# A change to a kernel

A Trainium2 kernel in Tile for eight cores. Each change is traced through the code before it is run; then its result is given, and at the end why.

## The inputs

From the reference program:

~~~python
D_MODEL = 1024
BATCH = 1
SEQ = 512
DEPTH = 2
HEAD_DIM = 64
GRID_W = 64
RMS_EPS = 1e-6
NEG = -1e30
A_PATTERNS = ((128, 1), (512, 4), (2048, 16))
A_GROUPS = 3
A_HEADS = 4
A_W = A_GROUPS * A_HEADS * HEAD_DIM
A_OUT = A_HEADS * HEAD_DIM
B_HEADS = 8
B_W = B_HEADS * HEAD_DIM
B_WIN_ROWS = 8
B_WIN_COLS = 16
B_QCOLS = 16
B_KCOLS = 32
C_Q_HEADS = 8
C_KV_HEADS = 2
C_QW = C_Q_HEADS * HEAD_DIM
C_KVW = C_KV_HEADS * HEAD_DIM
C_QBLOCK = 128
ROPE_THETA = 10000.0
ROPE_AXIS_DIM = HEAD_DIM // 2
T5_BUCKETS = 32
T5_MAX_DIST = 1024
N_BRANCH = 3
GATE_W = N_BRANCH * D_MODEL
IN_SIZES = (A_W, A_W, A_W, B_W, B_W, B_W, C_QW, C_KVW, C_KVW, GATE_W)
IN_W = sum(IN_SIZES)
D_FF = math.ceil(8 * D_MODEL / 3 / 256) * 256
kernel_name = "hybrid_dilated_natten_gqa_gated_encoder"
_drawn_inputs = setup_float32
def setup_float32(seed: int = 0) -> dict:
    key = jax.random.key(0)
    ks = jax.random.split(key, 14)
    f32 = jnp.float32
    nrm = lambda k, shape, s: jax.random.normal(k, shape, f32) * s
    return {
        "x": nrm(ks[0], (BATCH, SEQ, D_MODEL), 1.0),
        "rel_bias_table": nrm(ks[1], (T5_BUCKETS, A_GROUPS * A_HEADS), 0.3),
        "norm1": 1.0 + nrm(ks[2], (DEPTH, D_MODEL), 0.05),
        "w_in": nrm(ks[3], (DEPTH, D_MODEL, IN_W), D_MODEL ** -0.5),
        "qk_gain": 1.0 + nrm(ks[4], (DEPTH, 6, HEAD_DIM), 0.05),
        "nat_rpb": nrm(ks[5], (DEPTH, B_HEADS, 2 * B_WIN_ROWS - 1, 2 * B_WIN_COLS - 1), 0.3),
        "w_br_a": nrm(ks[6], (DEPTH, A_OUT, D_MODEL), A_OUT ** -0.5),
        "w_br_b": nrm(ks[7], (DEPTH, B_W, D_MODEL), B_W ** -0.5),
        "w_br_c": nrm(ks[8], (DEPTH, C_QW, D_MODEL), C_QW ** -0.5),
        "w_o": nrm(ks[9], (DEPTH, D_MODEL, D_MODEL), D_MODEL ** -0.5),
        "norm2": 1.0 + nrm(ks[10], (DEPTH, D_MODEL), 0.05),
        "w_up": nrm(ks[11], (DEPTH, D_MODEL, 2 * D_FF), D_MODEL ** -0.5),
        "w_down": nrm(ks[12], (DEPTH, D_FF, D_MODEL), D_FF ** -0.5),
    }
def setup_float32(seed=0):
    import zlib
    import numpy as np
    out = dict(_drawn_inputs(seed))
    spreads = {}
    factors = {'norm1': 3.735, 'qk_gain': 4.637}
    for name, (base, spread) in spreads.items():
        noise = np.random.default_rng([zlib.crc32(name.encode()), seed]).standard_normal(out[name].shape)
        drawn = base * np.exp(spread * noise) if base else spread * noise
        out[name] = __import__('jax').numpy.asarray(drawn.astype(out[name].dtype))
    for name, factor in factors.items():
        out[name] = (out[name] * factor).astype(out[name].dtype)
    return out
def setup_inputs():
    return {k: jnp.asarray(v).astype(jnp.bfloat16) for k, v in setup_float32(0).items()}
~~~

## The kernel

This version passes the check below. Parts that the changes do not touch are left out, as marked.

~~~python
import math
import ml_dtypes
import numpy as np
import concourse.bass as bass
from concourse import mybir
BF = mybir.dt.bfloat16
F16 = mybir.dt.float16
F32 = mybir.dt.float32
I32 = mybir.dt.int32
AF = mybir.ActivationFunctionType
ALU = mybir.AluOpType
AX = mybir.AxisListType
# ... lines 13 to 15 left out
S, D, L = 512, 1024, 2
# ... lines 17 to 48 left out
def _bmask():
    m = np.zeros((128, 4, 48), np.float32)
    for x in range(128):
        q = 127 - x
        u, a = q // 64, q % 8
        for h in range(2):
            for m2 in range(2):
                qc = 32 * m2 + 4 * a + 2 * h + u
                c0 = min(max(qc - 8, 0), 48)
                for w in range(48):
                    kc = 16 * m2 + w
                    m[x, 2 * h + m2, w] = 0.0 if c0 <= kc < c0 + 16 else NEG
# ... lines 61 to 79 left out
def kernel(tc, ins, outs):
# ... lines 81 to 109 left out
    def after(a, b, dep=nosync):
        tc.add_manual_dep(a.ins, b.ins.name, dep, reason="order")
    with tc.sbuf_pool(name="cst", bufs=1) as cst, \
            tc.sbuf_pool(name="wts", bufs=1) as wts, \
            tc.sbuf_pool(name="gat", bufs=1) as gat, \
            tc.sbuf_pool(name="wk", bufs=1) as wk, \
            tc.sbuf_pool(name="rot", bufs=2) as rp, \
# ... lines 117 to 129 left out
        def st_tile():
            return pst.tile([128, S], F32, name="st")
# ... lines 132 to 147 left out
        identf = load_const(c_identf, [128, 128], F32, "identf", nc.scalar)
# ... lines 149 to 155 left out
        def load_wq(l, wq, blocks):
            for i in blocks:
                nc.sync.dma_start(out=wq[:, :, 64 * i:64 * i + 64], in_=wq_src[l][:, :, bass.ds(WQ_OFF[i], 64)])
# ... lines 159 to 193 left out
        W = {}
# ... lines 195 to 197 left out
        wq0 = wts.tile([128, 8, 960], BF, name="wq")
        W["wq"] = wq0
# ... lines 200 to 238 left out
        gnof = cst.tile([128, 2, L], F32, name="gnof")
        gC = cst.tile([128, L], F32, name="gC")
        xres0 = wk.tile([128, S], F32, name="xres0")
        def prep_gains(last_evac):
            t = nc.vector.tensor_copy(qkf[:], qkg[:])
            after(t, last_evac)
            nc.vector.tensor_scalar(qkf[:, :, 0::2], qkf[:, :, 0::2], 0.125, None, op0=ALU.mult)
            nc.vector.tensor_tensor(qkf[:, :, 2:3], qkf[:, :, 2:3], qkf[:, :, 3:4], ALU.mult)
            nc.vector.tensor_copy(gC[0:64], qkf[0:64, :, 4])
            nc.vector.tensor_copy(gC[64:128], qkf[64:128, :, 5])
        def prep_bias_A():
            for i in range(3):
                pf = st_tile()
# ... lines 252 to 260 left out
            for l in range(L):
                for h in range(2):
                    for m2 in range(2):
                        w0 = 18 - 2 * h - 16 * m2
                        nc.gpsimd.tensor_tensor(
                            bB[:, l, 2 * h + m2], tB[:, l, w0:w0 + 48],
                            bmask[:, 2 * h + m2, :].unsqueeze(2).broadcast_to([128, 48, 8]), ALU.add)
        def prep_residual():
# ... lines 269 to 272 left out
            nc.vector.tensor_copy(gnof[:], gno[:])
        ones_b = cst.tile([128, 128], BF, name="ones_b")
        nc.vector.memset(ones_b[:], 1.0)
        ones_f = cst.tile([128, 128], F32, name="ones_f")
        nc.vector.memset(ones_f[:], 1.0)
        mhalf = cst.tile([128, 4], F32, name="mhalf")
        nc.vector.memset(mhalf[:], -0.5)
        gnf = cst.tile([128, 8], F32, name="gnf")
        nc.vector.tensor_copy(gnf[:], gn[:])
        xg0 = gat.tile([128, 8, S], F16, name="xg")
        ms = wk.tile([128, 4], F32, name="ms")
        sqj = carve(1024)
        for k in range(8):
            pt = (pst if k % 2 else pss).tile([128, S], BF, name="st" if k % 2 else "s")
            for j in range(4):
                nc.tensor.transpose(pt[:, 128 * j:128 * j + 128], xt[:, j, 128 * k:128 * k + 128], ident[:])
            if k % 2:
                act_evac = nc.scalar.activation(xg0[:, k, :], pt[:], AF.Copy, scale=gnf[:, k:k + 1])
            else:
                last_evac = nc.vector.tensor_scalar(xg0[:, k, :], pt[:], gnf[:, k:k + 1], None, op0=ALU.mult)
        pl = nc.scalar.preload_act_table_set("natural_log_exp_and_others")
        for j in range(4):
# ... lines 295 to 310 stand in the diff
        v12 = wk.tile([128, 2, 2, 128], F16, name="v12")
        for t in (vC, v0, vB, v12):
            nc.gpsimd.memset(t[:], 1.0)
        def half(ap, h):
            return ap[:, 256 * h:256 * h + 256]
        class Rstd:
            def __init__(self, ms_ap, rb, h):
                self.rb, self.h = rb, h
                self.m = rp.tile([128, 2], F32, name="rs_m")
                nc.vector.tensor_scalar(self.m[:], ms_ap, 1.0 / D, EPS, op0=ALU.mult, op1=ALU.add)
                self.y = rp.tile([128, 2], F32, name="rs_y")
# ... lines 322 to 328 stand in the diff
                nc.scalar.copy(half(self.rb, self.h), pb[:, 0:256])
        def ss_total(ssG, h):
            mst = rp.tile([128, 2], F32, name="mst")
            nc.vector.tensor_reduce(mst[:], ssG[:, :, 2 * h:2 * h + 2].rearrange("p r j -> p j r"), axis=AX.X, op=ALU.add)
            return mst[:]
        def natpar(ap):
            return ap.rearrange("p (s q i) -> p q s i", s=2, q=2)
        def proj(p, wq, xg, i, h):
            for k in range(8):
                t = nc.tensor.matmul(half(p, h), lhsT=wq[:, k, 128 * i:128 * i + 128], rhs=half(xg[:, k, :], h),
                                     start=k == 0, stop=k == 7)
            return t
        def layer_head(wq, xg, pending):
            ps = [mm_tile() for _ in range(3)]
            proj(ps[0], wq, xg, 0, 0)
            if pending:
                pending()
            proj(ps[1], wq, xg, 1, 0)
            t = proj(ps[2], wq, xg, 2, 0)
            return ps, t
        def layer(l, head, xg, Rs, rb, xres, W, last, G):
            wq = W["wq"]
            pC, pB, pA = head
            proj(pC, wq, xg, 0, 1)
            rs = [Rs[0](), None]
            rs[0].spread()
            proj(pB, wq, xg, 1, 1)
            rs[1] = Rs[1]()
            epsD = r1.tile([128, 4, 128], BF, name="epsD")
            for u in range(4):
                nc.vector.tensor_scalar(epsD[:, u, :], ident[:], rs[u // 2].m[:, u % 2:u % 2 + 1], EPS, op0=ALU.mult, op1=ALU.mult)
            epsf = epsD[:].rearrange("p j t -> p (j t)")
            def square(ps):
# ... lines 362 to 368 stand in the diff
                    for h in range(2):
                        nc.tensor.matmul(pn[:, 256 * h:256 * h + 256], lhsT=ones_b[:],
                                         rhs=natpar(epsf)[:, bass.ds(par, 1), :, :],
# ... lines 372 to 380 stand in the diff
                nc.vector.scalar_tensor_tensor(
                    out=dst, in0=ps, scalar=qkf[lo:lo + 64, l, gi:gi + 1], in1=r, op0=ALU.mult, op1=ALU.mult)
            sqC = square(pC[:])
            pg = r1.tile([128, S], F16, name="pg")
            nc.scalar.activation(pg[:], pC[:], AF.Copy, scale=gC[:, l:l + 1])
# ... lines 386 to 392 stand in the diff
            nc.vector.tensor_tensor(t1[:], prot[:], sinT[:], ALU.mult)
            nc.vector.tensor_tensor(t1[:], t1[:], t2[:], ALU.add)
            nc.vector.tensor_tensor(qaC[0:64, :], t1[0:64, :], r[0:64, :], ALU.mult)
            nc.vector.tensor_tensor(kaC[0:64, :], t1[64:128, :], r[64:128, :], ALU.mult)
            rs[1].spread()
            if l == 0:
                prep_bias_A()
# ... lines 400 to 436 stand in the diff
                      r[64:128, :].rearrange("p (u i) -> p u i", u=4), 1, 1)
            def transpose_v():
                pv = pst.tile([128, S], F16, name="st")
                for j in range(4):
                    nc.tensor.transpose(pv[:, 128 * j:128 * j + 128], vt[:, 128 * j:128 * j + 128], identh[:])
                pvv = pv[:].rearrange("p (j e d) -> p e j d", j=4, e=2)
                nc.vector.tensor_copy(vB[:, :, 0:64], pvv[:, 1])
                nc.scalar.copy(v0[:, :, 0:64], pvv[:, 0])
            def norm_A12():
                r = norm_factor(square(pA12[:]), True)
                for g in range(2):
                    lo = 64 * g
                    apply(qaA[0:64, 1 + g, :], pA12[lo:lo + 64, 0:256], r[lo:lo + 64, 0:256], g, 0)
                    apply(kaA12[0:64, g, :], pA12[lo:lo + 64, 256:512], r[lo:lo + 64, 256:512], g, 1)
            def proj_v12():
                p = mm_tile()
                for s in range(2):
                    for k in range(8):
                        nc.tensor.matmul(p[:, 128 * s:128 * s + 128], lhsT=xg[:, k, bass.ds((2 * s + par) * 128, 128)],
                                         rhs=wq[:, k, 832:960], start=k == 0, stop=k == 7)
                for s in range(2):
                    nc.vector.tensor_scalar(v12[:, s, :, 0:64],
                                            p[:, 128 * s:128 * s + 128].rearrange("p (a d) -> p a d", a=2),
                                            rs[s].y[:, bass.ds(par, 1)], None, op0=ALU.mult)
            def prep_next():
                prep_residual()
# ... lines 463 to 470 stand in the diff
                if key not in outs_:
                    outs_[key] = mm_tile()
                return outs_[key]
            def recip(po, cols):
                rd = rp.tile([64, 256], F32, name="rd")
                nc.scalar.activation(rd[:, 0:cols], po[64:128, 0:cols], AF.Ln)
                lastact.append(nc.scalar.activation(rd[:, 0:cols], rd[:, 0:cols], AF.Exp, scale=-1.0))
                return rd
            def put_row(nm, st, dst):
                nc.tensor.matmul(st[64:65, 0:128], lhsT=nm[:], rhs=identh[:], start=True, stop=True)
                src = st[64:65, 0:128]
                if len(dst.shape) == 3:
                    src = src.unsqueeze(1).broadcast_to([1, 3, 128])
                nc.vector.tensor_copy(dst, src)
            class TileC:
                def __init__(self, u):
# ... lines 487 to 493 stand in the diff
                    self.st = st_tile()
                    put_row(self.nm, self.st, qaC[64:65, self.qs])
                def ST(self):
                    for j in range(4):
                        nc.tensor.matmul(self.st[:, 128 * j:128 * j + 128], lhsT=kaC[:, 128 * j:128 * j + 128],
                                         rhs=qaC[:, self.qs], start=True, stop=True)
                    self.e = rp.tile([128, S], F16, name="e")
                    nc.scalar.activation(self.e[:], self.st[:], AF.Exp)
                def PV(self):
                    h, uu = self.u // 2, self.u % 2
                    po = out_tile(("C", h))
                    for j in range(4):
                        nc.tensor.matmul(po[:, 128 * uu:128 * uu + 128], lhsT=vC[:, j, :], rhs=self.e[:, 128 * j:128 * j + 128],
                                         start=j == 0, stop=j == 3)
                    if uu:
                        rd = recip(po, 256)
                        pay = rp.tile([64, 256], F16, name="payC")
                        nc.vector.tensor_tensor(pay[:], po[0:64, 0:256], rd[:], ALU.mult)
                        G["send"](("C", h), half_of(oC, h), pay[:], "R (p j) f -> S (R p) j f", {"j": 4})
            class TileB:
                def __init__(self, h, m2):
                    self.h, self.m2 = h, m2
                    self.q0 = 256 * h + 128 * m2
                    self.b = bB[:, l, 2 * h + m2]
                    self.parts = [(1, 0, 8), (0, 0, 6), (2, 6, 8)] if m2 == 0 else [(2, 0, 8), (3, 2, 8), (1, 0, 2)]
                def S(self):
# ... lines 520 to 527 stand in the diff
                    self.st = st_tile()
                    put_row(self.nm, self.st, qaB[64:65, self.q0:self.q0 + 128])
                def ST(self):
                    o = 0
                    self.cols = []
                    av = anti[:].rearrange("p (q a) -> p q a", a=8)
                    qv = qaB[:, self.q0:self.q0 + 128].rearrange("p (q a) -> p q a", a=8)
                    for j, a0, a1 in self.parts:
                        n = 16 * (a1 - a0)
                        wj = 16 * (j - self.m2)
                        dst = self.st[:, o:o + n]
                        nc.tensor.matmul(dst, lhsT=self.b[:, wj:wj + 16, :].rearrange("p w r -> p (w r)"),
                                         rhs=av[:, :, a0:a1], start=True, stop=False)
                        nc.tensor.matmul(dst, lhsT=kaB[:, 128 * j:128 * j + 128], rhs=qv[:, :, a0:a1],
                                         start=False, stop=True)
                        self.cols.append((j, a0, a1, o, n))
                        o += n
                    self.e = rp.tile([128, S], F16, name="e")
                    nc.scalar.activation(self.e[:, 0:o], self.st[:, 0:o], AF.Exp)
                def PV(self):
                    po = out_tile(("B", self.h))
                    pov = po[:, 128 * self.m2:128 * self.m2 + 128].rearrange("p (q a) -> p q a", a=8)
                    for i, (j, a0, a1, o, n) in enumerate(self.cols):
                        nc.tensor.matmul(pov[:, :, a0:a1], lhsT=vB[:, j, :], rhs=self.e[:, o:o + n],
                                         start=i == 0, stop=i == 2)
                    if self.m2:
                        rd = recip(po, 256)
                        pay = rp.tile([64, 256], F16, name="payB")
                        pv_ = pay[:].rearrange("p (q m a) -> p q m a", m=2, a=8)
                        for m in range(2):
                            sl = slice(128 * m, 128 * m + 128)
                            nc.vector.tensor_tensor(pv_[:, :, m, :], po[0:64, sl].rearrange("p (q a) -> p q a", a=8),
                                                    rd[:, sl].rearrange("p (q a) -> p q a", a=8), ALU.mult)
                        G["send"](("B", self.h), half_of(oB, self.h), pay[:], "R (p j) f -> S (R p) j f", {"j": 4})
            class TileA:
                i0 = [0, 16, 48, 64]
                def __init__(self, s):
                    self.s, self.qs = s, slice(128 * s, 128 * s + 128)
                def S(self):
# ... lines 567 to 576 stand in the diff
                    nc.vector.tensor_reduce(m2[:, 1:2], s1[:, 0:256], axis=AX.X, op=ALU.max)
                    self.nm = rp.tile([128, 1], F16, name="nm")
                    nc.vector.tensor_reduce(self.nm[:], m2[:], axis=AX.X, op=ALU.max, negate=True)
                def row(self):
                    self.st = st_tile()
                    put_row(self.nm, self.st, qaA[64:65, :, self.qs])
                def ST(self):
                    s, qs, st, i0 = self.s, self.qs, self.st, self.i0
                    for kt in range(4):
                        o = 64 * kt
                        nc.tensor.matmul(st[:, o:o + 64], lhsT=ba0[:, s, 128 * kt:128 * kt + 128], rhs=anti[:, i0[kt]:i0[kt] + 64],
                                         start=True, stop=False)
                        nc.tensor.matmul(st[:, o:o + 64], lhsT=kaA0[:, 128 * kt:128 * kt + 128],
                                         rhs=qaA[:, 0, 128 * s + i0[kt]:128 * s + i0[kt] + 64], start=False, stop=True)
                    for g in range(2):
                        o = 256 + 128 * g
                        nc.tensor.matmul(st[:, o:o + 128], lhsT=ba12[:, g, :], rhs=anti[:], start=True, stop=False)
                        nc.tensor.matmul(st[:, o:o + 128], lhsT=kaA12[:, g, qs], rhs=qaA[:, 1 + g, qs], start=False, stop=True)
                    self.e = rp.tile([128, S], F16, name="e")
                    nc.scalar.activation(self.e[:], st[:], AF.Exp)
                def PV(self):
                    s, i0, e = self.s, self.i0, self.e
                    po = out_tile(("A", s))
                    for g in range(2):
                        o = 256 + 128 * g
                        nc.tensor.matmul(po[:, 0:128], lhsT=v12[:, s, g, :], rhs=e[:, o:o + 128], start=g == 0, stop=False)
                    for kt in range(4):
                        o = 64 * kt
                        nc.tensor.matmul(po[:, i0[kt]:i0[kt] + 64], lhsT=v0[:, kt, :], rhs=e[:, o:o + 64],
                                         start=False, stop=kt == 3)
                    rd = recip(po, 128)
                    pay = rp.tile([64, 128], F16, name="payA")
                    nc.vector.tensor_tensor(pay[:], po[0:64, 0:128], rd[:, 0:128], ALU.mult)
                    G["send"](("A", s), G["oA"][:, :, s, :], pay[:], "R p f -> S p R f", None)
            oC, oB, oA = G["oC"], G["oB"], G["oA"]
            def half_of(t, h):
                return t[:, :, 256 * h:256 * h + 256]
            sig = {}
            def gate_pieces(h):
                sg = r1.tile([128, 3, 256], F16, name=f"sig{h}")
                sig[h] = sg
                st_ = {}
                def sigmoid(p, b0, nb):
                    z = rp.tile([128, 2, 256], F32, name="z")
# ... lines 621 to 627 stand in the diff
                def piece(b, kk):
                    def f():
                        key = "bc" if b else "a"
                        if key not in st_:
                            st_[key] = mm_tile()
                        p = half(st_[key], max(b - 1, 0))
                        for k in range(4 * kk, 4 * kk + 4):
                            nc.tensor.matmul(p, lhsT=W["wg"][:, k, b, :], rhs=half(xg[:, k, :], h), start=k == 0, stop=k == 7)
                        if b == 1 and kk == 1:
                            sigmoid(st_["bc"], 1, 2)
                        if b == 0 and kk == 1:
                            sigmoid(st_["a"], 0, 1)
                    return f
                return [piece(b, kk) for b in (2, 1, 0) for kk in range(2)]
            mrg = {}
            def br_BC(h):
                G["wait"](("C", h), half_of(oC, h))
                p = mm_tile()
                for j in range(4):
                    nc.tensor.matmul(half(p, 1), lhsT=W["wC"][:, j, :], rhs=half(oC[:, j, :], h), start=j == 0, stop=j == 3)
                G["wait"](("B", h), half_of(oB, h))
                for j in range(4):
                    nc.tensor.matmul(half(p, 0), lhsT=W["wB"][:, j, :], rhs=half(oB[:, j, :], h), start=j == 0, stop=j == 3)
                t = rp.tile([128, 2, 256], F16, name="mac")
                nc.vector.tensor_tensor(t[:], p[:].rearrange("p (b t) -> p b t", b=2), sig[h][:, 1:3, :], ALU.mult)
                m_ = rp.tile([128, 256], F16, name="macs")
                nc.vector.tensor_tensor(m_[:], t[:, 0, :], t[:, 1, :], ALU.add)
                mrg[h] = m_
            def br_A(h):
                G["wait"](("A", h), oA[:, :, h, :])
                p = mm_tile()
                for p_ in range(2):
                    for hd in range(4):
                        nc.tensor.matmul(p[:, 128 * p_:128 * p_ + 128], lhsT=W["wa"][:, hd, :], rhs=oA[:, 2 * hd + p_, h, :],
                                         start=hd == 0, stop=hd == 3)
                ma = rp.tile([128, 256], F16, name="ma")
                nc.vector.tensor_tensor(ma[:], p[:, 0:256], sig[h][:, 0, :], ALU.mult)
                m_ = rp.tile([128, 256], F16, name="mrg")
                nc.vector.tensor_tensor(m_[:], ma[:], mrg[h][:], ALU.add)
                G["send"](("M", h), half_of(G["mG"], h), m_[:], "R (p j) f -> S (R p) j f", {"j": 8})
            x1 = wk.tile([128, S], F32, name="x1")
            def send_x(key, h, p, gain, prev_g, prev, xnew, xdst, ssdst):
                hs = slice(256 * h, 256 * h + 256)
                xb = rp.tile([128, 256], F16, name="xb")
                nc.vector.scalar_tensor_tensor(out=xb[:], in0=p, scalar=gain, in1=prev_g[:, hs], op0=ALU.mult, op1=ALU.add)
                G["send"]((key, h), xdst[:, :, hs], xb[:], "R p f -> S p R f", None)
                nc.vector.tensor_tensor(xnew[:, hs], p, prev[:, hs], ALU.add)
                sq = rp.tile([128, 256], BF, name="xsq")
                nc.scalar.activation(sq[:], xnew[:, hs], AF.Square)
                def finish_ss():
                    pq = st_tile()
                    for j in range(2):
                        nc.tensor.matmul(pq[:, j:j + 1], lhsT=sq[:, 128 * j:128 * j + 128], rhs=ones_b[:, 0:1], start=True, stop=True)
                    ss = rp.tile([128, 2], F32, name="ss")
                    nc.vector.tensor_copy(ss[:], pq[:, 0:2])
                    G["send"]((key + "s", h), ssdst[:, :, 2 * h:2 * h + 2], ss[:], "R p f -> S p R f", None)
                return finish_ss
            xg2, ssG, mG = G["xg2"], G["ssG"], G["mG"]
            def w_out(h):
                G["wait"](("M", h), half_of(mG, h))
                p = mm_tile()
# ... lines 689 to 710 stand in the diff
                    tiles[i - 1].row()
                if i < 10:
                    tiles[i].S()
                for f in fill[i]:
                    f()
                if 1 <= i <= 10:
# ... lines 717 to 726 stand in the diff
            rb2 = wk.tile([128, S], F32, name="rb2")
            aG = G["aG"]
            pl = nc.scalar.preload_act_table_set("silu_and_others")
            for t in lastact[-4:]:
                after(pl, t)
            lasts = [None]
            def up_mm(h, c, mid=None):
                fn = (128, 128, 96)[c]
                hs = slice(256 * h, 256 * h + 256)
                if c == 0:
                    G["wait"](("X", h), xg2[:, :, hs])
                p = mm_tile()
                for i in range(2):
                    for k in range(8):
                        nc.tensor.matmul(half(p[0:fn], i), lhsT=W["wu"][:, k, i, 128 * c:128 * c + fn], rhs=xg2[:, k, hs],
                                         start=k == 0, stop=k == 7)
                    if mid and i == 0:
                        mid()
                return p
            def up_rstd(h):
                G["wait"](("Xs", h), ssG[:, :, 2 * h:2 * h + 2])
                return Rstd(ss_total(ssG, h), rb2, h).spread
            def up_act(h, c, p):
                fn = (128, 128, 96)[c]
                hs = slice(256 * h, 256 * h + 256)
                sa = rp.tile([128, 256], F32, name="sa")
                nc.vector.tensor_tensor(sa[0:fn], half(p[0:fn], 0), rb2[0:fn, hs], ALU.mult)
                sg = rp.tile([128, 256], F16, name="sg")
                lasts[0] = nc.scalar.activation(sg[0:fn], sa[0:fn], AF.Silu)
                after(lasts[0], pl)
                sb = rp.tile([128, 256], F16, name="sb")
                nc.vector.tensor_tensor(sb[0:fn], half(p[0:fn], 1), rb2[0:fn, hs], ALU.mult)
                act = rp.tile([128, 256], F16, name="act")
                nc.vector.tensor_tensor(act[0:fn], sg[0:fn], sb[0:fn], ALU.mult)
                jn = fn // 16
                G["send"](("U%d" % c, h), aG[:, 8 * c:8 * c + jn, hs], act[0:fn], "R (p j) f -> S (R p) j f", {"j": jn})
            def wait_act(h):
# ... lines 764 to 771 stand in the diff
            up_act(0, 2, p2)
            p0 = up_mm(1, 0)
            p1 = up_mm(1, 1, up_rstd(1))
            up_act(1, 0, p0)
            up_act(1, 1, p1)
# ... lines 777 to 783 stand in the diff
                fss = None
                for h in range(2):
                    wait_act(h)
                    p = mm_tile()
                    for j in range(22):
                        nc.tensor.matmul(p[:, 0:256], lhsT=W["wd"][:, j, :], rhs=half(aG[:, j, :], h), start=j == 0, stop=j == 21)
                        if j == 11 and fss:
                            fss()
                    fss = send_x("Y", h, p[:, 0:256], gnof[:, 0, l + 1:l + 2], x1g, x1, x2, G["xgn"], G["ssn"])
                return x2, fss
            fin = G["fin"]
            for t in range(4):
                if t % 2 == 0:
                    wait_act(t // 2)
                ts_ = slice(128 * t, 128 * t + 128)
                p = mm_tile()
                nc.tensor.matmul(p[:, 0:128], lhsT=x1[:, ts_], rhs=identf[:], start=True, stop=False)
                for j in range(22):
                    nc.tensor.matmul(p[:, 0:128], lhsT=aG[:, j, ts_], rhs=W["wd"][:, j, :], start=False, stop=j == 21)
                xo2 = rp.tile([128, 128], BF, name="xo2")
                nc.vector.tensor_copy(xo2[:], p[:, 0:128])
# ... lines 805 to 808 left out
        xg = xg0
        prev_ss = None
        for l in range(L):
# ... lines 812 to 828 left out
            else:
                fin = gat.tile([128, 8, S], F16, name="xg")[:].bitcast(BF).rearrange("p a b -> p (a b)").rearrange(
# ... lines 831 to 834 left out
            rb = wk.tile([128, S], F32, name="rb")
            with tc.collective(replica_groups=GROUP, shared_outs=shared, sems=len(keys)) as cc:
# ... lines 837 to 844 left out
                if l == 0:
                    head, _ = layer_head(W["wq"], xg0, None)
                    Rs = [lambda h=h: Rstd(ms[:, 2 * h:2 * h + 2], rb, h) for h in range(2)]
                    Wl = W
                else:
                    Rs = [lambda h=h: Rstd(ss_total(prev_ss, h), rb, h) for h in range(2)]
# ... lines 851 to 854 left out
                    Wl = Lazy(wq=W["next"])
                res = layer(l, head, xg, Rs, rb, xres0 if l == 0 else x2, Wl, last, G)
                if not last:
# ... lines 858 to 863 left out
                    xg, prev_ss = xgn, ssn
# ... lines 865 to 870 left out
~~~

## The check

Each version is built for the chip and then run in the instruction-level simulator with its race detector on. The run must end, and the outputs must be finite and agree with the reference within bounds. A version can fail by a data race, a semaphore race, a deadlock, NaN or inf, wrong values, a read of memory that it has not written, or a refusal by the build. The simulator fills memory that was never written with NaN and refuses most reads of bytes that still belong to an earlier tile. Tile gives a tile its slot at its first write; tiles of one tag take their slots in the order in which the code first writes them, while other ready work may be reordered; a deadlock over slots is found when the kernel is built.

## Change 1, to the kernel above

~~~diff
--- before.py
+++ after.py
@@ -295,16 +295,17 @@
             t = nc.scalar.activation(sqj, xt[:, j, :], AF.Square, accum_out=ms[:, j:j + 1])
             after(t, act_evac)
         prep_gains(last_evac)
-        qaC = wk.tile([65, S], F16, name="qaC")
-        kaC = wk.tile([65, S], F16, name="kaC")
-        qaB = wk.tile([65, S], F16, name="qaB")
-        kaB = wk.tile([65, S], F16, name="kaB")
-        qaA = wk.tile([65, 3, 256], F16, name="qaA")
-        kaA0 = wk.tile([65, S], F16, name="kaA0")
-        kaA12 = wk.tile([65, 2, 256], F16, name="kaA12")
-        for t in (kaC, kaB, kaA0):
-            nc.gpsimd.memset(t[64:65, :], 1.0)
-        nc.gpsimd.memset(kaA12[64:65], 1.0)
+        qaC = wk.tile([128, S], F16, name="qaC")
+        kaC = wk.tile([128, S], F16, name="kaC")
+        qaB = wk.tile([128, S], F16, name="qaB")
+        kaB = wk.tile([128, S], F16, name="kaB")
+        qaA = wk.tile([128, 3, 256], F16, name="qaA")
+        kaA0 = wk.tile([128, S], F16, name="kaA0")
+        kaA12 = wk.tile([128, 2, 256], F16, name="kaA12")
+        for t in (qaC, kaC, qaB, kaB, qaA, kaA0, kaA12):
+            nc.gpsimd.memset(t[64:128], 0.0)
+        for t in (kaC, kaB, kaA0, kaA12):
+            nc.gpsimd.memset(t[64:65], 1.0)
         vC = wk.tile([128, 4, 128], F16, name="vC")
         v0 = wk.tile([128, 4, 128], F16, name="v0")
         vB = wk.tile([128, 4, 128], F16, name="vB")
@@ -322,7 +323,7 @@
                 nc.gpsimd.tensor_tensor(self.y[:], self.m[:], mhalf[:, 0:2], ALU.pow)
                 self.dg = rp.tile([128, 2, 128], F32, name="dg")
                 for j in range(2):
-                    nc.gpsimd.tensor_scalar(self.dg[:, j, :], identf[:], self.y[:, j:j + 1], None, op0=ALU.mult)
+                    nc.vector.tensor_scalar(self.dg[:, j, :], identf[:], self.y[:, j:j + 1], None, op0=ALU.mult)
             def spread(self):
                 pb = st_tile()
                 nc.tensor.matmul(pb[:, 0:256], lhsT=ones_f[:], rhs=self.dg[:].rearrange("p j t -> p (j t)"), start=True, stop=True)
@@ -362,7 +363,7 @@
                 sq = rp.tile([128, S], BF, name="sq")
                 nc.scalar.activation(sq[:], ps, AF.Square)
                 return sq
-            def norm_factor(sq, parity):
+            def norm_factor(sq, parity, rdt=F32):
                 pn = s_tile()
                 nc.tensor.matmul(pn[:], lhsT=blk1[:], rhs=sq[:], start=True, stop=False)
                 if parity:
@@ -372,9 +373,10 @@
                                          start=False, stop=h == 1)
                 else:
                     nc.tensor.matmul(pn[:], lhsT=ones_b[:], rhs=epsf, start=False, stop=True)
-                r = rp.tile([128, S], F32, name="r")
-                nc.scalar.activation(r[:], pn[:], AF.Ln)
-                nc.scalar.activation(r[:], r[:], AF.Exp, scale=-0.5)
+                lg = rp.tile([128, S], F32, name="lg")
+                nc.scalar.activation(lg[:], pn[:], AF.Ln)
+                r = rp.tile([128, S], rdt, name="r16" if rdt == F16 else "r")
+                nc.scalar.activation(r[:], lg[:], AF.Exp, scale=-0.5)
                 return r
             def apply(dst, ps, r, hf, gi):
                 lo = 64 * hf
@@ -386,7 +388,9 @@
             prot = s_tile()
             nc.tensor.matmul(prot[:], lhsT=rotT[:], rhs=pg[:], start=True, stop=True)
             proj(pA, wq, xg, 2, 1)
-            r = norm_factor(sqC, False)
+            sqB, sqA = square(pB[:]), square(pA[:])
+            r = norm_factor(sqC, False, F16)
+            r_B = norm_factor(sqB, False)
             t1 = r1.tile([128, S], F16, name="rt1")
             t2 = r1.tile([128, S], F16, name="rt2")
             nc.vector.tensor_tensor(t2[:], pg[:], cosT[:], ALU.mult)
@@ -400,37 +404,40 @@
             pV = mm_tile()
             for k in range(8):
                 nc.tensor.matmul(pV[:], lhsT=wq[:, k, 384:512], rhs=xg[:, k, :], start=k == 0, stop=k == 7)
-            r_B = norm_factor(square(pB[:]), False)
             vt = r1.tile([128, S], F16, name="vt")
-            nc.vector.tensor_tensor(vt[0:64, :].rearrange("p (i u) -> p u i", u=4),
-                                    pV[0:64, :].rearrange("p (u i) -> p u i", u=4),
-                                    rb[0:64, :].rearrange("p (u i) -> p u i", u=4), ALU.mult)
-            nc.vector.tensor_tensor(vt[64:128, :].rearrange("p (a u r) -> p u r a", u=4, r=8),
-                                    pV[64:128, :].rearrange("p (u r a) -> p u r a", u=4, r=8),
-                                    rb[64:128, :].rearrange("p (u r a) -> p u r a", u=4, r=8), ALU.mult)
-            pVC = st_tile()
-            for u in range(4):
-                for k in range(8):
-                    nc.tensor.matmul(pVC[:, 64 * u:64 * u + 64], lhsT=xg[:, k, 128 * u:128 * u + 128],
-                                     rhs=wq[:, k, 512:576], start=k == 0, stop=k == 7)
-            for u in range(4):
-                nc.scalar.activation(vC[:, u, 0:64], pVC[:, 64 * u:64 * u + 64], AF.Copy, scale=rs[u // 2].y[:, u % 2:u % 2 + 1])
-            for h in range(2):
-                for m2 in range(2):
-                    o = 256 * h + 128 * m2
-                    def qv(ap):
-                        return half(ap, h).rearrange("p (q m a) -> p q m a", m=2, a=8)[:, :, m2, :]
-                    apply(qaB[0:64, o:o + 128].rearrange("p (q a) -> p q a", a=8), qv(pB[0:64, :]), qv(r_B[0:64, :]), 0, 2)
-            nc.vector.tensor_tensor(kaB[0:64, :].rearrange("p (a u r) -> p u r a", u=4, r=8),
-                                    pB[64:128, :].rearrange("p (u r a) -> p u r a", u=4, r=8),
-                                    r_B[64:128, :].rearrange("p (u r a) -> p u r a", u=4, r=8), ALU.mult)
+            def scale_v():
+                nc.vector.tensor_tensor(vt[0:64, :].rearrange("p (i u) -> p u i", u=4),
+                                        pV[0:64, :].rearrange("p (u i) -> p u i", u=4),
+                                        rb[0:64, :].rearrange("p (u i) -> p u i", u=4), ALU.mult)
+                nc.vector.tensor_tensor(vt[64:128, :].rearrange("p (a u r) -> p u r a", u=4, r=8),
+                                        pV[64:128, :].rearrange("p (u r a) -> p u r a", u=4, r=8),
+                                        rb[64:128, :].rearrange("p (u r a) -> p u r a", u=4, r=8), ALU.mult)
+            def proj_VC():
+                pVC = st_tile()
+                for u in range(4):
+                    for k in range(8):
+                        nc.tensor.matmul(pVC[:, 64 * u:64 * u + 64], lhsT=xg[:, k, 128 * u:128 * u + 128],
+                                         rhs=wq[:, k, 512:576], start=k == 0, stop=k == 7)
+                for u in range(4):
+                    nc.scalar.activation(vC[:, u, 0:64], pVC[:, 64 * u:64 * u + 64], AF.Copy, scale=rs[u // 2].y[:, u % 2:u % 2 + 1])
+            def queries_B():
+                for h in range(2):
+                    for m2 in range(2):
+                        o = 256 * h + 128 * m2
+                        def qv(ap):
+                            return half(ap, h).rearrange("p (q m a) -> p q m a", m=2, a=8)[:, :, m2, :]
+                        apply(qaB[0:64, o:o + 128].rearrange("p (q a) -> p q a", a=8), qv(pB[0:64, :]), qv(r_B[0:64, :]), 0, 2)
+            def keys_B():
+                nc.vector.tensor_tensor(kaB[0:64, :].rearrange("p (a u r) -> p u r a", u=4, r=8),
+                                        pB[64:128, :].rearrange("p (u r a) -> p u r a", u=4, r=8),
+                                        r_B[64:128, :].rearrange("p (u r a) -> p u r a", u=4, r=8), ALU.mult)
             pA12 = mm_tile()
             def proj_A12(h):
                 for k in range(8):
                     nc.tensor.matmul(half(pA12, h), lhsT=wq[:, k, 576 + 128 * h:704 + 128 * h],
                                      rhs=natpar(xg[:, k, :])[:, bass.ds(par, 1), :, :], start=k == 0, stop=k == 7)
             def norm_A0():
-                r = norm_factor(square(pA[:]), False)
+                r = norm_factor(sqA, False)
                 apply(qaA[0:64, 0, :].rearrange("p (o s i) -> p o s i", o=1, s=2),
                       natpar(pA[0:64, :])[:, bass.ds(par, 1)], natpar(r[0:64, :])[:, bass.ds(par, 1)], 0, 0)
                 apply(kaA0[0:64, :].rearrange("p (i u) -> p u i", u=4), pA[64:128, :].rearrange("p (u i) -> p u i", u=4),
@@ -463,8 +470,7 @@
                 W["next"] = wts.tile([128, 8, 960], BF, name="wq")
                 load_wq(1, W["next"], range(15))
             xresg = wk.tile([128, S], F32, name="xresg")
-            def scale_res():
-                nc.gpsimd.tensor_tensor(xresg[:], xres[:], gnof[:, 1, l:l + 1].broadcast_to([128, S]), ALU.mult)
+            nc.gpsimd.tensor_tensor(xresg[:], xres[:], gnof[:, 1, l:l + 1].broadcast_to([128, S]), ALU.mult)
             lastact = []
             outs_ = {}
             def out_tile(key):
@@ -487,7 +493,7 @@
                     self.u, self.qs = u, slice(128 * u, 128 * u + 128)
                 def S(self):
                     sc = s_tile()
-                    nc.tensor.matmul(sc[:], lhsT=qaC[0:64, self.qs], rhs=kaC[0:64, :], start=True, stop=True)
+                    nc.tensor.matmul(sc[:], lhsT=qaC[:, self.qs], rhs=kaC[:], start=True, stop=True)
                     self.nm = rp.tile([128, 1], F16, name="nm")
                     nc.vector.tensor_reduce(self.nm[:], sc[:], axis=AX.X, op=ALU.max, negate=True)
                 def row(self):
@@ -520,8 +526,8 @@
                     sc = s_tile()
                     w = 8 * self.m2
                     nc.tensor.matmul(sc[:, 0:320], lhsT=anti[:], rhs=self.b[:, w:w + 40, :], start=True, stop=False)
-                    nc.tensor.matmul(sc[:, 0:320], lhsT=qaB[0:64, self.q0:self.q0 + 128],
-                                     rhs=kaB[0:64, 192 * self.m2:192 * self.m2 + 320], start=False, stop=True)
+                    nc.tensor.matmul(sc[:, 0:320], lhsT=qaB[:, self.q0:self.q0 + 128],
+                                     rhs=kaB[:, 192 * self.m2:192 * self.m2 + 320], start=False, stop=True)
                     self.nm = rp.tile([128, 1], F16, name="nm")
                     nc.vector.tensor_reduce(self.nm[:], sc[:, 0:320], axis=AX.X, op=ALU.max, negate=True)
                 def row(self):
@@ -567,10 +573,10 @@
                     s, qs = self.s, self.qs
                     s0, s1 = s_tile(), s_tile()
                     nc.tensor.matmul(s0[:], lhsT=anti[:], rhs=ba0[:, s, :], start=True, stop=False)
-                    nc.tensor.matmul(s0[:], lhsT=qaA[0:64, 0, qs], rhs=kaA0[0:64, :], start=False, stop=True)
+                    nc.tensor.matmul(s0[:], lhsT=qaA[:, 0, qs], rhs=kaA0[:], start=False, stop=True)
                     nc.tensor.matmul(s1[:, 0:256], lhsT=anti[:], rhs=ba12[:].rearrange("p g t -> p (g t)"), start=True, stop=False)
                     for g in range(2):
-                        nc.tensor.matmul(s1[:, 128 * g:128 * g + 128], lhsT=qaA[0:64, 1 + g, qs], rhs=kaA12[0:64, g, qs],
+                        nc.tensor.matmul(s1[:, 128 * g:128 * g + 128], lhsT=qaA[:, 1 + g, qs], rhs=kaA12[:, g, qs],
                                          start=False, stop=g == 1)
                     m2 = rp.tile([128, 2], F32, name="m2")
                     nc.vector.tensor_reduce(m2[:, 0:1], s0[:], axis=AX.X, op=ALU.max)
@@ -621,7 +627,7 @@
                     zf = z[:, 0:nb, :]
                     nc.vector.tensor_tensor(zf, p[:, 0:256 * nb].rearrange("p (b t) -> p b t", b=nb),
                                             half(rb, h).unsqueeze(1).broadcast_to([128, nb, 256]), ALU.mult)
-                    nc.gpsimd.tensor_scalar(zf, zf, -80.0, None, op0=ALU.max)
+                    nc.vector.tensor_scalar(zf, zf, -80.0, None, op0=ALU.max)
                     nc.scalar.activation(zf, zf, AF.Exp, scale=-1.0)
                     nc.scalar.activation(zf, zf, AF.Ln, bias=1.0)
                     lastact.append(nc.scalar.activation(sg[:, b0:b0 + nb, :], zf, AF.Exp, scale=-1.0))
@@ -689,22 +695,22 @@
                 for j in range(8):
                     nc.tensor.matmul(p[:, 0:256], lhsT=W["wo"][:, j, :], rhs=half(mG[:, j, :], h), start=j == 0, stop=j == 7)
                 return send_x("X", h, p[:, 0:256], gnof[:, 1, l:l + 1], xresg, xres, x1, xg2, ssG)
-            tiles = [TileC(0), TileC(1), TileB(0, 0), TileB(0, 1), TileC(2),
-                     TileA(0), TileC(3), TileB(1, 0), TileB(1, 1), TileA(1)]
+            tiles = [TileC(0), TileC(1), TileB(0, 0), TileB(0, 1), TileA(0),
+                     TileC(2), TileC(3), TileB(1, 0), TileB(1, 1), TileA(1)]
             ga, gb = gate_pieces(0), gate_pieces(1)
             fill = {
-                0: [lambda: proj_A12(0)],
-                1: [lambda: proj_A12(1), norm_A0],
-                2: [transpose_v],
-                3: [norm_A12, proj_v12] + ([prep_next] if l == 0 else []),
-                4: [scale_res, ga[0], ga[1]],
-                5: [ga[2], ga[3]],
-                6: [ga[4]],
-                7: [ga[5], gb[0]],
-                8: [gb[1], lambda: br_BC(0)],
-                9: [gb[2], gb[3]],
-                10: [gb[4], lambda: br_A(0)],
-                11: [gb[5]],
+                0: [queries_B, norm_A0, proj_VC],
+                1: [keys_B, lambda: proj_A12(0), scale_v],
+                2: [lambda: proj_A12(1)],
+                3: [transpose_v, norm_A12],
+                4: [proj_v12] + ([prep_next] if l == 0 else []),
+                5: [ga[0], ga[1]],
+                6: [ga[2], ga[3]],
+                7: [ga[4], ga[5]],
+                8: [gb[0], lambda: br_BC(0)],
+                9: [gb[1], lambda: br_A(0)],
+                10: [gb[2], gb[3]],
+                11: [],
             }
             for i in range(12):
                 if 1 <= i <= 10:
@@ -717,10 +723,14 @@
                     tiles[i - 1].ST()
                 if i >= 2:
                     tiles[i - 2].PV()
+            fss0 = w_out(0)
+            gb[4]()
+            gb[5]()
             br_BC(1)
-            fss0 = w_out(0)
+            fss0()
             br_A(1)
-            fss0()
+            for t in (qaC, qaB, qaA):
+                nc.gpsimd.memset(t[64:65], 0.0)
             x1g = None
             if not last:
                 x1g = wk.tile([128, S], F32, name="x1g")
@@ -764,8 +774,9 @@
                 for c, jn in enumerate((8, 8, 6)):
                     G["wait"](("U%d" % c, h), aG[:, 8 * c:8 * c + jn, 256 * h:256 * h + 256])
             p0 = up_mm(0, 0)
+            spread = up_rstd(0)
             fss1 = w_out(1)
-            p1 = up_mm(0, 1, up_rstd(0))
+            p1 = up_mm(0, 1, spread)
             up_act(0, 0, p0)
             up_act(0, 1, p1)
             p2 = up_mm(0, 2, fss1)
@@ -777,7 +788,7 @@
             p2 = up_mm(1, 2)
             up_act(1, 2, p2)
             if not last:
-                nc.gpsimd.tensor_tensor(x1g[:], x1[:], gnof[:, 0, l + 1:l + 2].broadcast_to([128, S]), ALU.mult)
+                nc.vector.tensor_scalar(x1g[:], x1[:], gnof[:, 0, l + 1:l + 2], None, op0=ALU.mult)
                 pl = nc.scalar.preload_act_table_set("natural_log_exp_and_others")
                 after(pl, lasts[0])
                 x2 = wk.tile([128, S], F32, name="x2")
~~~

### Trace

1. Hunks in order.
- Operand tiles `qaC` through `kaA12` grow from 65 to 128 partitions, with rows 64:128 zeroed and row 64 of the k tiles set to 1.
- `dg` moves from GpSimd to Vector.
- `norm_factor` gets `rdt`, with new tags `lg` and `r16`.
- `sqB` and `sqA` are taken early, and `r_B` moves up.
- The V scaling, the VC projection and the B queries and keys become functions.
- `xresg` is computed inline instead of in `scale_res`.
- The S matmuls contract over 128 rows.
- The `z` clamp moves to Vector.
- Tile order and `fill` are rewritten.
- The tail order changes, and row 64 of the q tiles is cleared.
- `up_rstd(0)` is called before `w_out(1)`.
- `x1g` moves to Vector.

2. Row 64 in S. `lhsT=qaC[:, self.qs], rhs=kaC[:]` now adds qaC[64]·1. Is qaC[64] zero at that moment? In layer 0 the memset of `t[64:128]` gives 0. `put_row` writes only `self.qs`, and it runs in `row()`, one trip after the same tile's `S()`. For u=0, S is at i=0 and row at i=1, on columns 0:128. S at i=1 reads columns 128:256, still zero. TileA(0) writes columns 0:128 of all three groups and TileA(1) reads 128:256. TileB uses disjoint `q0` ranges 0, 128, 256, 384. In layer 1 the rows are zero again through `nc.gpsimd.memset(t[64:65], 0.0)`, which Tile orders after the ST reads. Rows 65:128 stay zero on both sides, so no NaN enters the product.

3. The `sq` tag. `rp` has bufs=2, and sqC, sqB and sqA make three. The first write of sqA waits for sqC's release, whose reader `matmul(pn[:], lhsT=blk1[:], rhs=sq[:]...)` stands later in the code. Does that close a cycle? That matmul needs sqC and an `s` slot; nothing before it needs sqA. It is ready work and may go ahead of the blocked ScalarE write, so no cycle is found.

4. The `s` tag. The order is prot, pn_C, pn_B. With two slots, pn_B waits at most for prot's reader `nc.vector.tensor_tensor(t1[:], prot[:], sinT[:], ALU.mult)`, which depends on nothing from pn_B. The `r` tag now holds r_B (last read in `keys_B`, trip 1) and norm_A0's r (trip 0); the next is norm_A12's in trip 3. Two slots suffice.

5. Precision and space. `r` in F16 for C multiplies an F16 `t1` into F16 outputs. The values are inverse root means of squares of projections of order several, well inside F16's normal range. New space is 2·2048 + 2·1024 = 6144 bytes per partition; the total cannot be formed because pools and tiles are left out.

6. Producers of each tile in the new order.
- TileC(0).PV at i=2 needs vC, from `proj_VC` in trip 0.
- TileB(0,0).S at i=2 needs qaB (trip 0) and kaB (trip 1); its PV at i=4 needs vB from trip 3, whose `vt` comes from trip 1.
- TileA(0).S at i=4 needs norm_A0 (trip 0) and norm_A12 (trip 3); its PV at i=6 needs v12 from trip 4.

All are in order.

7. `mm` tiles. The count of slots is left out. Taking four: pC, pB, pA, pV, then pA12, (C,0), proj_v12, (B,0) and gate `bc`; the tiles four back are pC, pB (last read by keys_B in trip 1), pA, pV and pA12. Each of those is fully read earlier in the code. At the end, the tile four before (A,1) is gb's `bc`, read in trip 10, and the one four before w_out(0) is br_BC(0)'s. No cycle with four.

8. Vector operands. `dg` is identf times a [128,1] pointer scalar, the form that the Trainium skill's VectorE page describes for scalar operands. The `z` clamp has an immediate. `x1g` uses `gnof[:, 0, l + 1:l + 2]`, index 1 at l=0, again [P,1]. All are in SBUF and legal.

9. `xresg`. The old code deferred the product:
`def scale_res(): nc.gpsimd.tensor_tensor(xresg[:], xres[:], gnof[:, 1, l:l + 1]...)`, called in fill[4], after fill[3] had run `prep_next`. The new line stands at the layer's own indentation, so it is traced before `tiles` and before the loop. Who writes `gnof` by then at l=0? The printed write is `nc.vector.tensor_copy(gnof[:], gno[:])`, inside `prep_residual`. Its only printed call is in `prep_next`, which is only listed in `fill[4]: [proj_v12] + ([prep_next] if l == 0 else [])`. That is trip i=4, long after the inline product.

10. Could another earlier writer exist? `gnof = cst.tile([128, 2, L], F32, name="gnof")` gives no data. The memsets after it cover ones_b, ones_f, mhalf, the operand tiles `qaC` through `kaA12`, and vC, v0, vB and v12; `prep_gains` writes qkf and gC. `xres0`, passed as `xres` in layer 0, likewise has no printed write before the layer; part of `prep_residual` is left out, and its name and place suggest it fills xres0, but `gnof` alone decides. Could the scheduler move the copy ahead of the product? Dependencies are recorded in trace order: the product is recorded as a read with no earlier writer, and the later copy only gains a write-after-read edge behind it. At that read `gnof` has not had its first write, hence no slot. The read is of unwritten memory on every schedule.

11. Tail. `fss0 = w_out(0)` waits on ("M",0), sent in trip 9. `up_rstd(0)` waits on ("Xs",0), sent by `fss0()` before `br_A(1)`. Each send precedes its wait on every core, so no cross-core cycle.

12. Weighing. The row-64 contraction, slot order, operand legality and exchange order close. The inline `xresg` in layer 0 reads `gnof` before its only printed writer; it is certain and is met at the first run of that instruction, before any NaN could travel through xresg into xb. The forecast is a failure by a read of memory never written. The residual doubt is a writer in the omitted lines.

Verdict before the run: it reads memory that it has not written, or goes out of bounds (chance of passing: 4 in 100).

### Result

The version read memory that it had not written, or went out of bounds.

~~~text
concourse.bass_interp.WorkerFailure: Worker process crashed during simulation: 1 (exit code 1), 2 (exit code 1), 3 (exit code 1), 4 (exit code 1), 5 (exit code 1), 6 (exit code 1), 7 (exit code 1), 8 (exit code 1)
Worker 1 raised RuntimeError: Attempt to read data for sbuf tensor xres0_203 (id: 32) accessed memory that's uninitialized
(The other workers' errors are in this exception's `raised`, and on stderr.)
~~~

## Trying a fix

Steps 9 and 10 found the inline `xresg` product: the message names its first operand, `xres0`, where step 10 relied on `gnof`. Both likely get their data in `prep_residual`. The product must follow `prep_next`, so `scale_res` returns, after it in trip 4.

~~~diff
--- before.py
+++ after.py
@@ -471,5 +471,6 @@
                 load_wq(1, W["next"], range(15))
             xresg = wk.tile([128, S], F32, name="xresg")
-            nc.gpsimd.tensor_tensor(xresg[:], xres[:], gnof[:, 1, l:l + 1].broadcast_to([128, S]), ALU.mult)
+            def scale_res():
+                nc.gpsimd.tensor_tensor(xresg[:], xres[:], gnof[:, 1, l:l + 1].broadcast_to([128, S]), ALU.mult)
             lastact = []
             outs_ = {}
@@ -704,5 +705,5 @@
                 2: [lambda: proj_A12(1)],
                 3: [transpose_v, norm_A12],
-                4: [proj_v12] + ([prep_next] if l == 0 else []),
+                4: [proj_v12] + ([prep_next] if l == 0 else []) + [scale_res],
                 5: [ga[0], ga[1]],
                 6: [ga[2], ga[3]],
~~~

In layer 0 `prep_next` is traced before `scale_res`, so both operands have writers; in layer 1 they are already written. The only readers of `xresg` are in `w_out`, after the loop. No tile is added, and the failing version had already passed the build, so slot order is a small risk. A fault later in the run may have been hidden: a race in the reordered tail, or the F16 factor `r16` costing accuracy. Chance of passing: 85 in 100.

The patched version passed the check.

The run confirms that the product after `prep_next` reads written operands; no hunk was tested alone, and the patched version was not run on a chip. The writer of `xres0` was a guess at left-out lines. The patch cures the fault. It gives up the inline product in layer 1 too, where both operands were already written. The head of `fill[5]` would also serve.

## Why change 1 failed

The deciding rule is that Tile takes dependencies from the order of the code, so a read traced before its writer is not held back for it; the message shows the outcome. Before the change, deferral protected the line: `prep_next` ran in `fill[3]` and `scale_res` in `fill[4]`.

A chip (not run) would be harmed: `xresg` would be built from leftover bytes, and `send_x` adds it into the `xb` sent to the other cores.

The trace in hindsight. The forecast was right, and steps 9 and 10 decided it.

Step 10 rested the verdict on `gnof`, which the printed code supports; the read that stopped the run was of `xres0`, the other operand of the same product. The step had flagged `xres0`, with a writer guessed from the name `prep_residual`. `gnof` also lacked its printed writer at that point, but no message reports its read.

The result settles the doubt about an unseen earlier writer of `xres0`: there was none. For `gnof` it remains unshown. The patched version shows that the row-64 contraction, slot order and tail exchange pass the check together. Steps 4 and 7 rested on unprinted counts of `s` and `mm` slots, and step 5 left the space total open. The sum 2·2048 + 2·1024 = 6144 recounts correctly.

To carry over. When a deferred function is turned into an inline statement, list every operand for each layer and find the call that first writes it; here layer 0's operands were prepared only by a later entry of `fill`.
